# A change to a kernel

A Trainium2 kernel in raw Bass. Each change is traced through the code before it is run; then its result is given, and at the end why.

## The inputs

From the reference program:

~~~python
D_MODEL = 1024
BATCH = 1
SEQ = 256
DEPTH = 1
HEAD_DIM = 64
N_HEADS_DIL = 8
N_HEADS_MOBA = 8
N_HEADS_SELF = N_HEADS_DIL + N_HEADS_MOBA
DIL_WIDTH = N_HEADS_DIL * HEAD_DIM
MOBA_WIDTH = N_HEADS_MOBA * HEAD_DIM
MIX_WIDTH = DIL_WIDTH + MOBA_WIDTH
DILATION_PAIRS = ((128, 1), (512, 4), (2048, 16))
MOBA_BLOCK = 256
MOBA_TOPK = 3
MOBA_QCHUNK = 16
N_BUCKETS = 32
MAX_DISTANCE = 2048
N_MEM = 256
N_HEADS_MEM = 4
HEAD_DIM_MEM = D_MODEL // N_HEADS_MEM
D_FF = 2816
CONV_WIDTH = 3
EPS = 1e-6
NEG_INF = -1e30
DEPTH_2 = 2
GRID_W = 64
CTX_LEN = 256
N_Q_HEADS = 8
N_KV_HEADS = 2
GQA_GROUP = N_Q_HEADS // N_KV_HEADS
HEAD_DIM_2 = 128
ATTN_WIDTH = N_Q_HEADS * HEAD_DIM_2
KV_WIDTH = N_KV_HEADS * HEAD_DIM_2
ROPE_THETA = 10000.0
ROPE_FREQS = HEAD_DIM_2 // 4
Q_BLOCK = 128
ATTN_SCALE = 1.0 / math.sqrt(HEAD_DIM_2)
GMLP_WIDTH = D_MODEL
GMLP_GROUPS = 4
GMLP_GROUP_DIM = GMLP_WIDTH // GMLP_GROUPS
CHUNK = 128
CONV_WIDTH_2 = D_MODEL
CONV_KERNEL = 31
N_BRANCHES = 3
def setup_inputs(seed=0):
    out = dict(first_inputs(seed))
    for name, value in second_inputs(seed + 1).items():
        if name != "x":
            out[name + "_2"] = value
    return out
def setup_inputs(seed=0):
    import zlib
    import numpy as np
    out = dict(_drawn_inputs(seed))
    spreads = {}
    factors = {'g_out_dil': 4.975,
     'g_out_moba': 4.935,
     'g_cross': 8.0,
     'g_mem': 8.0,
     'g_ffn': 4.575,
     'conv_b': 6.783,
     'ctx_2': 2.95,
     'q_norm_g_2': 8.0,
     'k_norm_g_2': 8.0,
     'conv_b_2': 7.782,
     'conv_norm_b_2': 8.0}
    for name, (base, spread) in spreads.items():
        noise = np.random.default_rng([zlib.crc32(name.encode()), seed]).standard_normal(out[name].shape)
        drawn = base * np.exp(spread * noise) if base else spread * noise
        out[name] = __import__('jax').numpy.asarray(drawn.astype(out[name].dtype))
    for name, factor in factors.items():
        out[name] = (out[name] * factor).astype(out[name].dtype)
    return out
~~~

## The kernel

This version passes the check below. Parts that the changes do not touch are left out, as marked.

~~~python
import math
from contextlib import ExitStack
import numpy as np
import concourse.bass as bass
from concourse import mybir
F32 = mybir.dt.float32
F32R = mybir.dt.float32r
I32 = mybir.dt.int32
ALU = mybir.AluOpType
ACT = mybir.ActivationFunctionType
AX = mybir.AxisListType
P = 128
S = 256
D = 1024
KT = D // P
NQ = 4
NW = 512
EPS = 1e-6
# ... lines 19 to 23 left out
NT1 = FF1 // P
# ... lines 25 to 31 left out
LAYERS = 2
class Step:
    def __init__(self, kind, after=None, **args):
        self.kind, self.after = kind, after or {}
        self.of = args.get("of")
        self.l, self.s, self.h, self.g = args.get("l"), args.get("s"), args.get("h"), args.get("g")
        self.c, self.j, self.half = args.get("c"), args.get("j"), args.get("half")
        self.res, self.xn, self.src, self.dst = args.get("res"), args.get("xn"), args.get("src"), args.get("dst")
        self.slot, self.own, self.out = args.get("slot"), args.get("own"), args.get("out")
        self.scale, self.shift, self.imm, self.banks = (args.get(k) for k in ("scale", "shift", "imm", "banks"))
        self.ready, self.wait, self.tab, self.tk = (args.get(k) for k in ("ready", "wait", "tab", "tk"))
        self.rq, self.rk, self.gv, self.gu = (args.get(k) for k in ("rq", "rk", "gv", "gu"))
        self.job, self.taps, self.rb_free = (args.get(k) for k in ("job", "taps", "rb_free"))
        self.tap, self.last = args.get("tap"), args.get("last")
        self.po = args.get("po")
        self.gate, self.first = args.get("gate"), args.get("first")
        self.evac, self.w, self.n0, self.typ = (args.get(k) for k in ("evac", "w", "n0", "typ"))
        self.k0, self.nk, self.cols, self.units, self.aux = (args.get(k) for k in ("k0", "nk", "cols", "units", "aux"))
# ... lines 50 to 71 left out
def make_plan():
    jobs = []
    def job(evac, w, n0, typ, slot, k0=0, nk=KT, n=NW, ready=None, **args):
        units = [[0, 1], [2, 3], [4, 5], [6, 7]] if nk == 8 else [[0, 1], [2, 3], [4], [5]]
        jb = Step("job", evac=evac, w=w, n0=n0, typ=typ, slot=slot, k0=k0, nk=nk, cols=n, units=units,
                             ready=ready or {}, aux=[[], [], [], []], **args)
        jobs.append(jb)
        return jb
    def put(jb, q, kind, **args):
        p = Step(kind, **args)
        jb.aux[q].append(p)
        return p
# ... lines 84 to 87 left out
    def transposed(jb, q, src, slot, ready, scale=None, shift=None, imm=1.0, banks=(0, 1, 2, 3)):
        return put(jb, q, "T", src=src, slot=slot, scale=scale, shift=shift, imm=imm, banks=banks,
                   after={"pe": ready})
    ada = [dict(l=l, c=c) for l in range(LAYERS) for c in range(6 * D // NW)]
    n_ada = [0]
    def ada_job():
# ... lines 94 to 112 stand in the diff
    j_kb = job("cp", "w_in", 2048, "W", 0, ready=u, dst=("RA", 1))
    j_vb = job("cp", "w_in", 2560, "A", 0, ready=u, dst=("Yc", 1))
    a3 = ada_job()
    um = quarters(t_m)
    j_km0 = job("cp", "w_kv", 0, "W", 1, ready=um, dst=("TT", 0))
    j_km1 = job("cp", "w_kv", 512, "W", 1, ready=um, dst=("TT", 1))
    a4 = ada_job()
    j_vm0 = job("cp", "w_kv", 1024, "A", 1, ready=um, dst=("cres", 0))
    j_vm0.after = {"act": [("pn_xn", st_m, 1, 1)]}
    j_vm1 = job("cp", "w_kv", 1536, "A", 1, ready=um, dst=("cres", 1))
    hosts = [j_qb, j_kb, j_vb, a3, j_km0, j_km1, j_vm0, j_vm1]
    srcs = {0: [("cp_done", j_va, 1, 1)], 1: [("cp_done", j_vb, 1, 1)]}
    last = None
    for g in range(8):
        h = hosts[g]
        last = put(h, 0, "ba", g=g, ready=srcs[g // 4])
        put(h, 2, "baT", of=last)
# ... lines 130 to 137 stand in the diff
    y_ready = {0: [("yn_lo", None, 0, 1)], 2: [("yn_lo", None, 0, 2)]}
    j_o0 = job("res", "w_out", 0, "A", 2, ready=y_ready, res="x")
    ada_job()
    j_o1 = job("res", "w_out", 512, "A", 2, res="x")
    def cross_norm(col, jb, wait_job):
        st = put(jb, 0, "pn_stat", res="x", xn="RB",
                 after={"act": [("res_done", wait_job, 1, 1)], "dve": []})
        return transposed(jb, 2, "RB", 0, [("pn_xn", st, 1, 1)], scale=("C1", col))
    t_c = cross_norm(24, ada_job(), j_o1)
    j_q0 = job("cp", "w_q", 0, "W", 0, ready=quarters(t_c), dst=("qT", 0))
    j_q1 = job("cp", "w_q", 512, "W", 0, dst=("qT", 1))
    mh = [ada_job() for _ in range(5)]
    mas = []
    for h in range(HEADS_MEM):
        m = put(mh[h], 0, "ma", h=h, slot=1, ready=[("cp_done", j_q1, 1, 1)])
# ... lines 153 to 155 left out
    j_mo0 = job("res", "w_o", 0, "A", 1, ready={q: [("ma_lo", mas[q], 1, 1)] for q in range(4)}, res="x")
    j_mo1 = job("res", "w_o", 512, "A", 1, res="x")
    put(mh[4], 3, "ctx_load", after={"pool": [("ma_pv", mas[3], 1, 1)]})
    t_f = cross_norm(32, ada_job(), j_mo1)
    def gate_up(c):
        n = min(NW, FF1 - c * NW)
        slot = 1 + (c // 2) % 2
# ... lines 163 to 183 left out
    def prenorm(jb, q, jt, qt, l, s, which, xn, slot, wait=(), po=None):
        st = put(jb, q, "pn_stat", res=s, xn=xn, after={"act": wait, "dve": wait}, po=po)
# ... lines 186 to 190 left out
    def mixer(l, s, t_h, slots, tab=None, kvc=None):
# ... lines 192 to 216 left out
        ba, bg, co = pair(0, "attn", a_), pair(1, "gmlp", b_), pair(2, "conv", b_)
# ... lines 218 to 229 left out
        kv.after = {"act": [("gl_o", gg0, 1, 1)]}
        rk = put(q0, 0, "rk", of=kv, s=s, tab=tab)
        q0.after = {"act": [("rk_done", rk, 1, 1)]}
        tk = put(q1, 2, "tk", of=rk, own=own)
        rq0 = put(q1, 0, "rq", of=q0, s=s, tab=tab)
        q1.after = {"act": [("rq_done", rq0, 1, 1)]}
        tq0 = put(ga1, 0, "tq", of=rq0, banks=(0, 1))
        rq1 = put(gg1, 0, "rq", of=q1, s=s, tab=tab)
        ga1.after = {"act": [("tk_pe", tk, 1, 1)]}
        gg1.after = {"act": [("rq_done", rq1, 1, 1)]}
# ... lines 240 to 261 left out
        ba[0].ready = ba[1].ready = {q: [("at_lo", at[2 * q + 1], 1, 1)] for q in range(NQ)}
# ... lines 263 to 268 left out
        ba[0].after = {"dve": [("sp_done", sp, 1, 1)]}
# ... lines 270 to 295 left out
    def ffn(l, s, host, wait, slot, qs=(0, 1, 2)):
        po = put(host, qs[0], "po", res=s, wait=wait)
# ... lines 298 to 330 left out
    po_c = Step("po", res="c", wait=last_f2)
# ... lines 332 to 337 left out
    kvc = job("kv", "win1", K_OFF, "A", 0, ready=quarters(t_c1), own=0)
    tab = put(f2[6], 0, "tab", l=1, s="x")
    po = put(kvc, 0, "po", res="x", wait=f2[-1])
    t_next = prenorm(kvc, 1, kvc, 3, 1, "x", 0, "RB", 1, po=po)
    J, wo = mixer(1, "x", t_next, (1, 0, 2), tab, kvc)
    f10 = job("relu2", "ff11", 0, "W", 1, c=0, out=0)
    t = ffn(1, "x", f10, wo[1], 1, (0, 0, 0))
    f1, f2 = mlp_jobs(1, "x", t, (1, 0, 2), f10)
    tail = [Step("po", res="x", wait=f2[-1])]
    count = {}
    frees = dict(cp="cp_done", q="q_cp", kv="kv_cp", res="res_done", gelu="ge_out", glu_a="gl_a", glu_g="gl_th",
                 gate="ga_th", branch="br_out", relu2="r2_relu", acc0="ac_cp", acc="ac_add", accy="y_cp", ycp="y_cp",
                 cgate="cg_cp", up="up_mul", ada="ad_cp")
    bank = {}
    def number(x, kind):
        x.n = count.get(kind, 0)
        count[kind] = x.n + 1
    def use(p, banks, after):
        p.bank_free = {b: bank[b] for b in banks if b in bank}
        for b in banks:
# ... lines 358 to 364 stand in the diff
                p.free, gb_count = gb_reader, gb_count + 1
            elif k in ("final", "gv_norm"):
                p.gb = gb_count
                gb_reader = {"final": ("fin_x", None, 0, 1), "gv_norm": ("gn_done", p, 1, 1)}[k]
            elif k == "T":
# ... lines 370 to 372 left out
            elif k == "pp_c":
                use(p, (3,), ("pp_c4", None, 0, 1))
            elif k == "pp":
                use(p, (0,), ("pp_cols", None, 0, 1))
            elif k == "pp2":
                use(p, (0, 1, 2), ("pp_cols2", None, 0, 1))
            elif k == "toep":
                use(p, (3,), ("tp_r", None, 0, 1))
            elif k == "ba":
                use(p, (0, 1), ("ba_sb", p, 2, 2))
            elif k == "baT":
                use(p, (2, 3), ("ba_pt", p.of, 2, 2))
# ... lines 385 to 391 stand in the diff
                use(p, (1,), ("ma_pt", p.of, 1, 1))
            elif k == "maV":
                use(p, (2,), ("ma_lo", p.of, 1, 1))
            elif k == "modT":
                use(p, (3,), ("mf_c", p.of, 1, 1))
# ... lines 397 to 399 left out
            elif k == "tq":
                use(p, p.banks, ("tq_cp", p, 1, 1))
            elif k == "tk":
                use(p, (2,), ("tk_cp", p, 1, 1))
            elif k == "at":
                use(p, (0, 1), ("at_p", p, 2, 2))
            elif k == "atT":
                use(p, (2, 3), ("at_pt", p.of, 1, 1))
            elif k == "atV":
                use(p, (2,), ("at_lo", p.of, 1, 1))
# ... lines 410 to 440 left out
    for i, jb in enumerate(jobs):
        jb.i = i
        jb.two_back = jobs[i - 2] if i >= 2 else None
# ... lines 444 to 459 left out
def build(nc, A, out):
    jobs, tail = make_plan()
    with ExitStack() as ctx:
        def sb(name, shape, dt=F32):
            return ctx.enter_context(nc.sbuf_tensor(name, shape, dt))
        sem = {n: ctx.enter_context(nc.semaphore(n)) for n in SEMS}
# ... lines 466 to 475 left out
        res = {"x": sb("xres", [P, 2 * D]), "c": sb("cres", [P, 2 * D])}
        RA, RB = sb("RA", [P, 2 * D]), sb("RB", [P, 2 * D])
        qT = sb("qT", [P, 8 * S])
        kvb = sb("kvb", [P, 4, 2 * S])
        Pb, PTb = sb("Pb", [P, 2, 2 * S]), sb("PTb", [P, 4 * S])
        AB = sb("AB", [P, 4 * S])
        GLP = sb("GLP", [P, KT, S + 2 * PAD2])
# ... lines 483 to 485 left out
        ident, ones = sb("ident", [P, P]), sb("ones", [P, P])
        C1, C2, CW = sb("C1", [P, P]), sb("C2", [P, 88]), sb("CW", [P, LAYERS, TAPS2 * KT])
# ... lines 488 to 499 left out
        aps = ctx.enter_context(nc.psum_tensor("aps", [P, 4, NW], F32))
# ... lines 501 to 508 left out
        PR = Yc[:, 0:7 * P].rearrange("p (i c) -> p i c", i=7)
# ... lines 510 to 541 left out
            if len(p.banks) == 4:
                return 1
            return 1 if b in (0, 3) else 3
        block = ctx.enter_context(nc.Block())
        @block.sync
# ... lines 547 to 566 stand in the diff
                        sp.wait_ge(lo_done[q], jb.i)
                    sp.dma_start(part(raw, jb, q), weight(jb, q)).then_inc(loaded[q], 16)
            wait(sp, ev("po_x", tail[0], 2, 2))
            sp.dma_start(out[0].rearrange("(m p) d -> p m d", p=P), rows(res["x"])).then_inc(sem["out_st"], 16)
            sp.wait_ge(sem["out_st"], 16)
        @block.gpsimd
        def _(pool):
            def load(dst, src, name):
                pool.dma_start(dst, src).then_inc(sem[name], 16)
            pool.memset(ident[:], 0.0).then_inc(sem["ident_ready"], 1)
            pool.wait_ge(sem["ident_ready"], 1)
            pool.affine_select(out=ident[:], in_=ident[:], compare_op=ALU.not_equal, fill=1.0, base=0,
                               pattern=[[-1, P]], channel_multiplier=1).then_inc(sem["ident_ready"], 1)
            pool.memset(ones[:], 1.0 / D).then_inc(sem["ones_ready"], 1)
            pool.dma_start(tabT[:], A["rel_bias"].rearrange("h b -> b h"),
                           allow_slow_non_contiguous=True).then_inc(sem["rb_in"], 16)
            load(OH, A["onehot"], "rb_in")
            load(MSK, A["mask"], "rb_in")
# ... lines 585 to 595 left out
            def toep(p):
# ... lines 597 to 604 left out
            def ba(p):
# ... lines 606 to 609 left out
            def ctx_load(p):
                wait(pool, *p.after["pool"])
# ... lines 612 to 630 left out
            def gb(p):
                if p.free:
                    wait(pool, p.free)
# ... lines 634 to 646 left out
            def ws_load(p):
# ... lines 648 to 652 left out
                load(tiles(Pb[:, 0, :], 4), A["gmlp_ws"][p.l].rearrange("g p q -> p g q"), "ws_in")
            stages = dict(wsT=ws_load, toep=toep, ba=ba, ctx_load=ctx_load, modfin=modfin, modT=mod_t, gb=gb, tab=tab)
            for jb in jobs:
                for q in range(NQ):
                    for p in jb.aux[q]:
                        if p.kind in stages:
                            stages[p.kind](p)
                if jb.evac == "ada":
                    wait(pool, ev("ad_cp", jb))
                    pool.dma_start(mod_dram.ap()[jb.l, :, jb.n0:jb.n0 + NW], stage[:]).then_inc(sem["ad_st"], 16)
        @block.tensor
        def _(pe):
            mm = nc.tensor.matmul
            def free(p):
# ... lines 667 to 677 stand in the diff
                free(p)
                pe.wait_ge(sem["pr_in2"], 16 * 16)
                nc.tensor.transpose(aps[:, 0, 0:88], PR[0:88, 1, :], ident[0:88, 0:88])
                for i in range(4):
                    t = nc.tensor.transpose(aps[:, 1 + i // 2, 124 * (i % 2):124 * (i % 2) + 124], PR[0:124, 2 + i, :],
                                            ident[0:124, 0:124])
                t.then_inc(sem["pp_pe2"], 1)
            def toep(p):
                free(p)
                pe.wait_ge(sem["rb_in"], 48)
                mm(aps[0:HEADS1, 3, 0:384], tabT[:], OH, start=True, stop=True).then_inc(sem["tp_pe"], 1)
            def T(p):
                wait(pe, *p.after["pe"])
# ... lines 691 to 699 left out
            def ba(p):
                free(p)
                wait(pe, *p.ready)
# ... lines 703 to 709 left out
            def baT(p):
                free(p)
# ... lines 712 to 716 left out
            def baV(p):
                free(p)
                v = tiles(Yc[:, (p.of.g // 4) * 4 * S:(p.of.g // 4 + 1) * 4 * S], 2)
                for hh in range(2):
# ... lines 721 to 723 left out
                    mm(o, v[:, 0, h * HD1:(h + 1) * HD1], PTb[:, hh * 2 * S:hh * 2 * S + S], start=True, stop=False)
                    t = mm(o[:, P:S], v[:, 1, h * HD1:(h + 1) * HD1], PTb[:, hh * 2 * S + S:hh * 2 * S + S + P],
                           start=False, stop=True)
                t.then_inc(sem["ba_pv"], 1)
            def yn_sum(p):
                pe.wait_ge(sem["ones_ready"], 1)
# ... lines 730 to 736 stand in the diff
                wait(pe, *p.ready)
                for m in range(2):
                    for i in range(2):
                        k = 2 * p.h + i
                        t = mm(aps[:, 0, m * S:(m + 1) * S], qT[:, k * S + m * P:k * S + m * P + P],
                               kmT[:, k // 4, (k % 4) * S:(k % 4) * S + S], start=i == 0, stop=i == 1)
                t.then_inc(sem["ma_s"], 1)
            def maT(p):
                free(p)
# ... lines 746 to 751 left out
            def maV(p):
                free(p)
# ... lines 754 to 829 left out
            def diag_mm(p):
                free(p)
                wait(pe, ev("gl_o", p.job), ev("dg_ready", p.of))
# ... lines 833 to 845 left out
            def ln_var(p):
                free(p)
                wait(pe, ev("ln_sq", p.of))
                ln_sum(p, RB, 3).then_inc(sem["ln_vs"], 1)
            stages = dict(pp_c=pp_c, pp=pp, pp2=pp2, toep=toep, T=T, ba=ba, baT=baT, baV=baV, ynM=yn_sum, ma=ma, maT=maT, maV=maV,
                          modT=mod_t, tq=tq, tk=tk, at=at, atT=atT, atV=atV, spatial=spatial, wsT=ws_t,
                          diag_mm=diag_mm, ln_mu=ln_mu, ln_var=ln_var)
            def unit(jb, q):
                pe.wait_ge(lo_done[q], jb.i + 1)
                wait(pe, *jb.ready.get(q, []))
                if q == 0 and jb.two_back:
                    wait(pe, jb.two_back.free)
                o = psum_job(jb)
                ks = jb.units[q]
                for i, k in enumerate(ks):
                    first, last = q == 0 and i == 0, q == NQ - 1 and i == len(ks) - 1
                    if jb.typ == "C":
                        mm(o[:, 0:NW], chi[:, k, :], whi[:, q, i, :], start=first, stop=False)
                        t = mm(o[:, 0:NW], chi[:, k, :], wlo[:, q, i, :], start=False, stop=last)
                    elif jb.typ == "A":
                        for m in range(2):
                            om = o[:, m * NW:(m + 1) * NW]
                            ah, al = ohi[:, jb.slot, k, m * P:(m + 1) * P], olo[:, jb.slot, k, m * P:(m + 1) * P]
                            mm(om, ah, whi[:, q, i, :], start=first, stop=False)
                            mm(om, ah, wlo[:, q, i, :], start=False, stop=False)
                            t = mm(om, al, whi[:, q, i, :], start=False, stop=last)
                    else:
                        for n in range(jb.cols // P):
                            on = o[:, n * S:(n + 1) * S]
                            wh, wl = whi[:, q, i, n * P:(n + 1) * P], wlo[:, q, i, n * P:(n + 1) * P]
                            mm(on, wh, ohi[:, jb.slot, k, :], start=first and n % 2 == 0, stop=False, skip_group_check=True)
# ... lines 877 to 882 stand in the diff
                        if p.kind in stages:
                            stages[p.kind](p)
                    unit(jb, q)
# ... lines 886 to 891 stand in the diff
                ins.then_inc(sem["act_step"], 1)
                act.wait_ge(sem["act_step"], steps[0])
            def squares(src, junk, line, name):
                for m in range(2):
                    A_(junk[:, m, :], src[:, m, :], ACT.Square, accum_out=st[:, line, m:m + 1]).then_inc(sem[name], 1)
            def pn_stat(p):
                wait(act, *p.after["act"])
                x, junk = rows(res[p.res]), rows(flat[p.xn])
                for m in range(2):
                    if p.po:
                        wait(act, ev("po_x", p.po, 2, m + 1))
                    A_(junk[:, m, :], x[:, m, :], ACT.Square, accum_out=st[:, p.n % 2, m:m + 1]).then_inc(sem["pn_ss"], 1)
            def final(p):
                wait(act, *p.after["act"])
                squares(rows(res["x"]), rows(RB), 4, "fin_ss")
            def T(p):
                if p.scale:
                    wait(act, ("pp_cols", None, 0, 1) if p.scale[0] == "C1" else ("mf_c", None, 0, MODS[p.scale[1:3]] + 1))
                for b in p.banks:
                    wait(act, ev("t_pe", p, 4, b + 1))
                    if p.scale:
                        for i in range(2):
                            k = 2 * b + i
                            t = A_(ohi[:, p.slot, k, :], aps[:, b, i * S:(i + 1) * S], ACT.Identity,
                                   scale=column(p.scale, k), bias=column(p.shift, k) if p.shift else 0.0)
# ... lines 917 to 923 stand in the diff
                d0 = 16 + (p.n % 2) * 16
                for hh in range(2):
                    wait(act, ev("ba_nm", p, 2, hh + 1))
                    for m in range(2):
# ... lines 928 to 931 left out
            def baT(p):
# ... lines 933 to 937 left out
            def baV(p):
                wait(act, ev("ba_pv", p.of))
                A_(RB[:, p.of.g * S:(p.of.g + 1) * S], aps[:, 0, 0:S], ACT.Copy).then_inc(sem["ba_y"], 1)
            def yn_squares(p):
                y = RB[:, p.half * 4 * S:(p.half + 1) * 4 * S]
                act.wait_ge(sem["ba_y"], 4 * (p.half + 1))
# ... lines 944 to 947 left out
                A_(AB[:], y, ACT.Square).then_inc(sem["yn_sq"], 1)
            def yn_hi(p):
                y = RB[:, p.half * 4 * S:(p.half + 1) * 4 * S]
                act.wait_ge(sem["yn_y"], p.half + 1)
                A_(ohi[:, p.slot, 4 * p.half:4 * p.half + 4, :], tiles(y, 4), ACT.Copy).then_inc(sem["yn_hi"], 1)
            def ma(p):
# ... lines 954 to 966 left out
            def maV(p):
                wait(act, ev("ma_pv", p.of))
                A_(ohi[:, p.of.slot, 2 * p.of.h:2 * p.of.h + 2, :], tiles(bank(2), 2), ACT.Copy).then_inc(sem["ma_hi"], 1)
# ... lines 970 to 1005 left out
            def atH(p):
                wait(act, ev("at_pv", p.of))
                A_(ohi[:, p.of.slot, p.of.h, :], aps[:, 2, 0:S], ACT.Copy).then_inc(sem["at_hi"], 1)
# ... lines 1009 to 1011 left out
            def conv0(p):
                wait(act, ev("gl_o", p.job))
# ... lines 1014 to 1017 left out
            def diag(p):
# ... lines 1019 to 1021 left out
                for i in range(4):
                    t = A_(Pb[:, p.n % 2, i * P:(i + 1) * P], ident[:], ACT.Copy,
                           scale=CW[:, p.l, p.tap * KT + 4 + i:p.tap * KT + 5 + i])
                t.then_inc(sem["dg_ready"], 1)
            def ln_mu(p):
                wait(act, ev("ln_d", p), p.rb_free)
                A_(RB[:], Yc[:], ACT.Square).then_inc(sem["ln_sq"], 1)
            def ln_out(p):
                wait(act, ev("ln_n", p.of))
                half = slice(p.half * 4 * S, (p.half + 1) * 4 * S)
                for k in range(4 * p.half, 4 * p.half + 4):
                    y = Yc[:, k * S:(k + 1) * S]
                    t = A_(y, y, ACT.Identity, scale=C2[:, 44 * p.l + 16 + k:44 * p.l + 17 + k],
                           bias=C2[:, 44 * p.l + 24 + k:44 * p.l + 25 + k])
                link(t)
                A_(RB[:, half], Yc[:, half], ACT.Tanh, scale=0.5).then_inc(sem["ln_th"], 1)
# ... lines 1038 to 1044 stand in the diff
            def cp(jb, g):
                name, c = jb.dst
                if name == "cres":
                    t = A_(vm[:, :, c * NW:(c + 1) * NW], tiles(g, 2), ACT.Copy)
                elif name == "TT":
# ... lines 1050 to 1053 left out
            def q_rows(jb, g):
                A_(rows(RA)[:, :, jb.c * NW:(jb.c + 1) * NW], tiles(g, 2), ACT.Copy)
                A_(TT[:, 0, :], g, ACT.Square).then_inc(sem["q_cp"], 1)
            def kv_rows(jb, g):
                gt = tiles(g, 2)
                A_(tiles(AB[:, 0:2 * S], 2), gt[:, :, 0:S], ACT.Copy)
                A_(tiles(kvb[:, jb.own + 1, :], 2), gt[:, :, S:2 * S], ACT.Copy)
                A_(tiles(AB[:, 2 * S:4 * S], 2), gt[:, :, 0:S], ACT.Square).then_inc(sem["kv_cp"], 1)
            def gelu(jb, g):
                link(A_(TT[:, 0, :], g, ACT.Square))
                A_(TT[:, 0, :], TT[:, 0, :], ACT.Copy, scale=GELU_A * GELU_B, bias=GELU_A).then_inc(sem["ge_sq"], 1)
# ... lines 1065 to 1067 left out
            def glu_a(jb, g):
                A_(AB[:], g, ACT.Copy).then_inc(sem["gl_a"], 1)
            def glu_g(jb, g):
                A_(TT[:, 1, :], g, ACT.Tanh, scale=0.5).then_inc(sem["gl_th"], 1)
            def gate(jb, g):
                A_(AB[:] if jb.n % 2 == 0 else TT[:, 1, :], g, ACT.Tanh, scale=0.5).then_inc(sem["ga_th"], 1)
# ... lines 1074 to 1083 left out
            def acc0(jb, g):
                A_(rows(RB)[:, :, jb.j * NW:(jb.j + 1) * NW], tiles(g, 2), ACT.Copy).then_inc(sem["ac_cp"], 1)
# ... lines 1086 to 1097 left out
            def cgate(jb, g):
# ... lines 1099 to 1101 left out
                A_(GLP[:, 0:n, PAD2:PAD2 + S], tiles(g[:, 0:n * S], n), ACT.Copy).then_inc(sem["cg_cp"], 1)
            def cgate_tanh(jb, g):
                n = jb.cols // P
                wait(act, ev("cg_v", jb))
                A_(TT[:, 1, 0:n * S], Yc[:, 0:n * S], ACT.Tanh, scale=0.5).then_inc(sem["cg_t"], 1)
            def up(jb, g):
# ... lines 1108 to 1110 left out
                A_(ohi[:, jb.out, k:k + n, :], tiles(TT[:, 0, 0:n * S], n), ACT.Copy, scale=0.5).then_inc(sem["up_hi"], 1)
# ... lines 1112 to 1115 left out
            evacs = dict(cp=cp, q=q_rows, kv=kv_rows, gelu=gelu, glu_a=glu_a, glu_g=glu_g, gate=gate, relu2=relu2, acc0=acc0,
                         ycp=ycp, accy=accy, cgate=cgate, ada=ada)
            second = dict(gelu=gelu_tanh, relu2=relu2_hi, cgate=cgate_tanh, up=up)
            def split(jb, q):
                act.wait_ge(loaded[q], 16 * (jb.i + 1))
# ... lines 1121 to 1128 stand in the diff
                    break
                nxt = jobs[jb.i + 1] if jb.i + 1 < len(jobs) else None
                for q in range(NQ):
                    for p in jb.aux[q]:
                        if p.kind in stages and p.kind not in LATE:
                            stages[p.kind](p)
                    if q == NQ - 1 and jb.evac in evacs:
                        act.wait_ge(used[NQ - 1], jb.i + 1)
                        wait(act, *jb.after.get("act", []))
# ... lines 1138 to 1143 left out
                    for p in jb.aux[q]:
                        if p.kind in LATE:
                            stages[p.kind](p)
        @block.vector
        def _(dve):
            tt, ts, stt = nc.vector.tensor_tensor, nc.vector.tensor_scalar, nc.vector.scalar_tensor_tensor
            steps = [0]
            conv_ops = [0]
            def link(ins):
                steps[0] += 1
                ins.then_inc(sem["dve_step"], 1)
                dve.wait_ge(sem["dve_step"], steps[0])
# ... lines 1156 to 1172 left out
            def pn_stat(p):
                wait(dve, *p.after["dve"])
                if p.po:
                    wait(dve, ev("po_x", p.po, 2, 2))
# ... lines 1177 to 1181 left out
                t.then_inc(sem["pn_xn"], 1)
            def final(p):
                wait(dve, *p.after["dve"])
# ... lines 1185 to 1191 left out
            def po(p):
                wait(dve, p.wait.free)
# ... lines 1194 to 1201 left out
            def T(p):
                if p.scale:
                    wait(dve, ("pp_cols", None, 0, 1) if p.scale[0] == "C1" else ("mf_c", None, 0, MODS[p.scale[1:3]] + 1))
                for b in p.banks:
                    wait(dve, ev("t_hi", p, 4, b + 1))
                    o = olo[:, p.slot, 2 * b:2 * b + 2, :]
                    if p.shift:
                        for i in range(2):
                            k = 2 * b + i
                            t = ts(aps[:, b, i * S:(i + 1) * S], aps[:, b, i * S:(i + 1) * S], column(p.scale, k),
                                   column(p.shift, k), ALU.mult, ALU.add)
                        link(t)
                        t = tt(o, tiles(bank(b), 2), f32(ohi[:, p.slot, 2 * b:2 * b + 2, :]), ALU.subtract)
                    elif p.scale:
                        for i in range(2):
                            k = 2 * b + i
                            t = stt(olo[:, p.slot, k, :], aps[:, b, i * S:(i + 1) * S], column(p.scale, k),
                                    f32(ohi[:, p.slot, k, :]), ALU.mult, ALU.subtract)
# ... lines 1220 to 1226 stand in the diff
                c = csb[:, 1, :].rearrange("p (v k) -> p k v", v=2)
                link(nc.vector.tensor_copy(chi[:, :, 0:2], c))
                tt(chi[:, :, 2:4], c, f32(chi[:, :, 0:2]), ALU.subtract).then_inc(sem["pp_c4"], 1)
            def pp(p):
# ... lines 1231 to 1236 stand in the diff
                    t = ts(CW[:, l, :], aps[:, 1 + l, 0:TAPS2 * KT], 0.5, None, ALU.mult)
                t.then_inc(sem["pp_cols2"], 1)
            def toep(p):
                dve.wait_ge(sem["tp_pe"], 1)
                tt(TR, aps[0:HEADS1, 3, 0:384], MSK, ALU.add).then_inc(sem["tp_r"], 1)
            def ba(p):
# ... lines 1243 to 1258 left out
                for hh in range(2):
                    wait(dve, ev("ba_p", p, 2, hh + 1))
                    e = d0 + 8 + 2 * hh
                    link(nc.vector.reciprocal(den[:, e:e + 2], den[:, e - 4:e - 2]))
                    for m in range(2):
                        x = Pb[:, hh, 0:P] if m == 0 else Pb[:, hh, P:3 * P]
                        t = ts(x, x, den[:, e + m:e + m + 1], None, ALU.mult)
                    t.then_inc(sem["ba_pn"], 1)
            def yn_scale(p):
# ... lines 1268 to 1274 stand in the diff
                    t = stt(y, y, C1[:, 16 + k:17 + k], rs, ALU.mult, ALU.mult)
                t.then_inc(sem["yn_y"], 1)
            def yn_lo(p):
                wait(dve, ("yn_y", None, 0, p.half + 1), ("yn_hi", None, 0, p.half + 1))
                k = slice(4 * p.half, 4 * p.half + 4)
                tt(olo[:, p.slot, k, :], tiles(RB[:, p.half * 4 * S:(p.half + 1) * 4 * S], 4), f32(ohi[:, p.slot, k, :]),
                   ALU.subtract).then_inc(sem["yn_lo"], 1)
            def ma(p):
                d0 = (p.n % 2) * 8
                wait(dve, ev("ma_s", p))
                link(nc.vector.tensor_reduce(den[:, d0:d0 + 2], tiles(bank(0), 2), AX.X, ALU.max, negate=True))
                ts(den[:, d0 + 2:d0 + 4], den[:, d0:d0 + 2], HD_MEM ** -0.5, None, ALU.mult).then_inc(sem["ma_nm"], 1)
                wait(dve, ev("ma_p", p))
                link(nc.vector.reciprocal(den[:, d0 + 6:d0 + 8], den[:, d0 + 4:d0 + 6]))
                for m in range(2):
                    t = ts(Pb[:, m, 0:S], Pb[:, m, 0:S], den[:, d0 + 6 + m:d0 + 7 + m], None, ALU.mult)
# ... lines 1291 to 1310 left out
            def rope(p):
                wait(dve, p.free)
# ... lines 1313 to 1412 left out
            def ln_var(p):
                wait(dve, ev("ln_vs", p))
                x, r, t_ = PTb[:, 0:S], PTb[:, S:2 * S], PTb[:, 2 * S:3 * S]
                link(ts(x, aps[:, 3, 0:S], EPS, None, ALU.add))
# ... lines 1417 to 1419 left out
            def ln_out(p):
                half, ks = slice(p.half * 4 * S, (p.half + 1) * 4 * S), slice(4 * p.half, 4 * p.half + 4)
                wait(dve, ev("ln_th", p))
                stt(RB[:, half], RB[:, half], 1.0, Yc[:, half], ALU.add, ALU.mult).then_inc(sem["ln_r"], 1)
# ... lines 1424 to 1430 stand in the diff
            def res_add(jb, g):
                dve.wait_ge(used[NQ - 1], jb.i + 1)
                x = rows(res[jb.res])[:, :, jb.n0:jb.n0 + NW]
                if jb.n:
# ... lines 1435 to 1440 left out
            def gelu_out(jb, g):
                wait(dve, ev("ge_t", jb))
                stt(rows(flat[jb.dst[0]])[:, :, jb.dst[1] * NW:(jb.dst[1] + 1) * NW], tiles(TT[:, 1, :], 2), 1.0, tiles(g, 2),
                    ALU.add, ALU.mult).then_inc(sem["ge_out"], 1)
            def glu_g(jb, g):
                wait(dve, ev("gl_th", jb), ev("gl_a", jb.of))
                stt(GLP[:, 4 * jb.half:4 * jb.half + 4, PAD2:PAD2 + S], tiles(TT[:, 1, :], 4), 1.0, tiles(AB[:], 4), ALU.add,
# ... lines 1448 to 1506 left out
            def cgate_silu(jb, g):
                n = jb.cols // P
                wait(dve, ev("cg_t", jb), ev("cg_v", jb))
                stt(AB[:, 0:n * S], TT[:, 1, 0:n * S], 1.0, Yc[:, 0:n * S], ALU.add, ALU.mult).then_inc(sem["cg_s"], 1)
            def up(jb, g):
# ... lines 1512 to 1515 left out
                tt(t0, AB[:, 0:n * S], g[:, 0:n * S], ALU.mult).then_inc(sem["up_mul"], 1)
# ... lines 1517 to 1521 left out
                stt(olo[:, jb.out, k:k + n, :], tiles(t0, n), 0.5, f32(ohi[:, jb.out, k:k + n, :]), ALU.mult,
                    ALU.subtract).then_inc(sem["up_lo"], 1)
            evacs = dict(res=res_add, gelu=gelu, branch=branch, relu2=relu2, acc=acc, accy=accy, ycp=ycp, cgate=cgate, up=up)
            second = dict(gelu=gelu_out, relu2=relu2_lo, cgate=cgate_silu, up=up_lo, glu_g=glu_g)
# ... lines 1526 to 1536 stand in the diff
                    po(tail[0])
                    break
                nxt = jobs[jb.i + 1] if jb.i + 1 < len(jobs) else None
                for q in range(NQ):
                    for p in jb.aux[q]:
                        if p.kind in stages and p.kind not in LATE:
                            stages[p.kind](p)
                    if q == NQ - 1 and jb.evac in evacs:
                        wait(dve, *jb.after.get("dve", []))
# ... lines 1546 to 1550 left out
                    for p in jb.aux[q]:
                        if p.kind in LATE:
                            stages[p.kind](p)
FIRST = ["x", "mem", "w_in", "g_mix", "g_out_dil", "g_out_moba", "w_out", "rel_bias", "g_cross", "g_mem", "w_q_mem", "w_kv_mem",
         "w_o_mem", "g_ffn", "w_gate", "w_up", "conv_w", "conv_b", "w_down", "g_final"]
# ... lines 1556 to 1558 left out
def views(t):
    A = {k: t[k] for k in ("rel_bias", "g_final", "onehot", "mask", "cos2", "sinpm")}
    for k in ("x", "mem", "w_in", "g_mix", "g_out_dil", "g_out_moba", "w_out", "g_cross", "g_mem", "g_ffn", "w_gate", "w_up",
              "conv_w", "conv_b", "w_down"):
        A[k] = t[k][0]
# ... lines 1564 to 1567 left out
        A[k] = t[k + "_2"]
# ... lines 1569 to 1585 left out
~~~

## The check

Each version is built for the chip and then run in the instruction-level simulator with its race detector on. The run must end, and the outputs must be finite and agree with the reference within bounds. A version can fail by a data race, a semaphore race, a deadlock, NaN or inf, wrong values, a read of memory that it has not written, or a refusal by the build. The simulator fills memory that was never written with NaN and refuses most reads of bytes that still belong to an earlier tile.

## Change 1, to the kernel above

~~~diff
--- before.py
+++ after.py
@@ -94,19 +94,21 @@
         a = ada[n_ada[0]]
         n_ada[0] += 1
         return job("ada", f"ada{a['l']}", a["c"] * NW, "C", None, l=a["l"], c=a["c"], ready={0: [("pp_c4", None, 0, 1)]})
-    a0 = ada_job()
-    put(a0, 0, "pp_c")
-    st_x = put(a0, 0, "pn_stat", res="x", xn="RB", after={"act": [("x_in", None, 0, 16)], "dve": [("x_in", None, 0, 16)]})
-    put(a0, 2, "pp")
-    t_x = transposed(a0, 3, "RB", 0, [("pn_xn", st_x, 1, 1)], scale=("C1", 0))
+    j_qa = job("cp", "w_in", 0, "W", 0, dst=("qT", 0))
+    st_x = put(j_qa, 0, "pn_stat", res="x", xn="RB", after={"act": [("x_in", None, 0, 16)], "dve": [("x_in", None, 0, 16)]})
+    put(j_qa, 0, "pp")
+    t_x = transposed(j_qa, 0, "RB", 0, [("pn_xn", st_x, 1, 1)], scale=("C1", 0))
     u = quarters(t_x)
-    j_qa = job("cp", "w_in", 0, "W", 0, ready=u, dst=("qT", 0))
-    st_m = put(j_qa, 0, "pn_stat", res="c", xn="RA", after={"act": [("m_in", None, 0, 16)], "dve": [("m_in", None, 0, 16)]})
-    put(j_qa, 1, "toep")
-    t_m = transposed(j_qa, 3, "RA", 1, [("pn_xn", st_m, 1, 1)], scale=("C1", 8))
+    j_qa.ready = u
+    j_qa.first, j_qa.aux[0] = [j_qa.aux[0][:1], [], j_qa.aux[0][1:], []], []
+    put(j_qa, 1, "pp_c")
     j_ka = job("cp", "w_in", 512, "W", 0, ready=u, dst=("qT", 1))
-    put(j_ka, 2, "pp2")
+    st_m = put(j_ka, 0, "pn_stat", res="c", xn="RA", after={"act": [("m_in", None, 0, 16)], "dve": [("m_in", None, 0, 16)]})
+    put(j_ka, 1, "toep")
+    t_m = transposed(j_ka, 3, "RA", 1, [("pn_xn", st_m, 1, 1)], scale=("C1", 8))
+    ada_job()
     j_va = job("cp", "w_in", 1024, "A", 0, ready=u, dst=("Yc", 0))
+    put(j_va, 1, "pp2")
     j_va.after = {"act": [("pp_cols2", None, 0, 1)]}
     j_qb = job("cp", "w_in", 1536, "W", 0, ready=u, dst=("RA", 0))
     j_qb.after = {"act": [("t_pe", t_m, 4, 4)]}
@@ -130,8 +132,8 @@
         put(h, 3, "baV", of=last)
     a5 = ada_job()
     put(j_km1, 1, "ynS", half=0)
-    put(a4, 0, "ynM", half=0)
-    put(j_vm0, 1, "ynL", slot=2, half=0)
+    put(j_vm0, 1, "ynM", half=0)
+    put(j_vm1, 1, "ynL", slot=2, half=0)
     put(a5, 0, "ynS", half=1)
     put(a5, 2, "ynM", half=1)
     put(a5, 3, "ynL", slot=2, half=1)
@@ -358,7 +360,7 @@
             bank[b] = after
     gb_reader, gb_count, conv_ops = None, 0, 0
     for jb in jobs + [None]:
-        for p in ([x for q in jb.aux for x in q] if jb else tail):
+        for p in ([x for q in (jb.first if jb is jobs[0] else []) + jb.aux for x in q] if jb else tail):
             number(p, p.kind)
             k = p.kind
             if k == "gb":
@@ -385,7 +387,7 @@
             elif k == "baV":
                 use(p, (0,), ("ba_y", p.of, 1, 1))
             elif k == "ynM":
-                use(p, (2,), ("yn_y", None, 0, p.half + 1))
+                use(p, (1,), ("yn_y", None, 0, p.half + 1))
             elif k == "ma":
                 use(p, (0,), ("ma_p", p, 1, 1))
             elif k == "maT":
@@ -547,20 +549,11 @@
         def _(sp):
             def load(dst, src, name):
                 sp.dma_start(dst, src).then_inc(sem[name], 16)
-            def small_loads():
-                r = 0
-                for name in ("g_mix", "g_mem", "g_out_dil", "g_out_moba", "g_cross", "g_ffn", "conv_b"):
-                    n = A[name].shape[0] // P
-                    load(PR[r:r + n, 0, :], A[name].rearrange("(k p) -> k p", p=P), "pr_in")
-                    r += n
-                load(PR[r:r + 3 * NT1, 0, :], A["conv_w"].rearrange("t (k p) -> (t k) p", p=P), "pr_in")
             load(PR[0:8, 6, :], A["c"][0].rearrange("(k p) -> k p", p=P), "c_in")
             load(PR[8:16, 6, :], A["c_ctx"].rearrange("(k p) -> k p", p=P), "c_in")
             load(rows(res["x"]), A["x"].rearrange("(m p) d -> p m d", p=P), "x_in")
             for jb in jobs:
                 if jb.i == 1:
-                    small_loads()
-                if jb.i == 2:
                     load(rows(res["c"]), A["mem"].rearrange("(m p) d -> p m d", p=P), "m_in")
                 for q in range(NQ):
                     if jb.i:
@@ -667,11 +660,12 @@
                 for e in p.bank_free.values():
                     wait(pe, e)
             def pp_c(p):
-                pe.wait_ge(sem["ident_ready"], 2)
+                free(p)
                 pe.wait_ge(sem["c_in"], 32)
                 nc.tensor.transpose(aps[:, 3, 0:16], PR[0:16, 6, :], ident[0:16, 0:16]).then_inc(sem["pp_pc"], 1)
             def pp(p):
                 free(p)
+                pe.wait_ge(sem["ident_ready"], 2)
                 pe.wait_ge(sem["pr_in"], 16 * 8)
                 nc.tensor.transpose(aps[:, 0, 0:P], PR[:, 0, :], ident[:]).then_inc(sem["pp_pe"], 1)
             def pp2(p):
@@ -730,7 +724,7 @@
                 pe.wait_ge(sem["yn_sq"], p.half + 1)
                 free(p)
                 for k in range(4):
-                    t = mm(aps[:, 2, 0:S], ones[:], AB[:, k * S:(k + 1) * S], start=k == 0, stop=k == 3)
+                    t = mm(aps[:, 1, 0:S], ones[:], AB[:, k * S:(k + 1) * S], start=k == 0, stop=k == 3)
                 t.then_inc(sem["yn_ss"], 1)
             def ma(p):
                 free(p)
@@ -877,6 +871,8 @@
                             mm(on, wh, olo[:, jb.slot, k, :], start=False, stop=False, skip_group_check=True)
                             t = mm(on, wl, ohi[:, jb.slot, k, :], start=False, stop=last, skip_group_check=True)
                 t.then_inc(used[q], 1)
+            for p in jobs[0].first[2]:
+                stages[p.kind](p)
             for jb in jobs:
                 for q in range(NQ):
                     for p in jb.aux[q]:
@@ -886,6 +882,12 @@
         @block.scalar
         def _(act):
             A_ = nc.scalar.activation
+            r = 0
+            for name in ("g_mix", "g_mem", "g_out_dil", "g_out_moba", "g_cross", "g_ffn", "conv_b"):
+                n = A[name].shape[0] // P
+                act.dma_start(PR[r:r + n, 0, :], A[name].rearrange("(k p) -> k p", p=P)).then_inc(sem["pr_in"], 16)
+                r += n
+            act.dma_start(PR[r:r + 3 * NT1, 0, :], A["conv_w"].rearrange("t (k p) -> (t k) p", p=P)).then_inc(sem["pr_in"], 16)
             steps = [0]
             def link(ins):
                 steps[0] += 1
@@ -917,7 +919,7 @@
                     else:
                         t = A_(ohi[:, p.slot, 2 * b:2 * b + 2, :], tiles(bank(b), 2), ACT.Copy, scale=p.imm)
                     t.then_inc(sem["t_hi"], t_step(p, b))
-            def tanh_c():
+            def pp_c(p):
                 act.wait_ge(sem["pp_pc"], 1)
                 A_(csb[:, 0, :], aps[:, 3, 0:16], ACT.Tanh, scale=0.5).then_inc(sem["pp_th"], 1)
             def ba(p):
@@ -1038,7 +1040,7 @@
                 wait(act, ev("ln_r", p))
                 A_(ohi[:, p.slot, 4 * p.half:4 * p.half + 4, :], tiles(RB[:, half], 4), ACT.Copy,
                    scale=0.5).then_inc(sem["ln_hi"], 1)
-            stages = dict(pn_stat=pn_stat, final=final, T=T, ba=ba, baT=baT, baV=baV, ynS=yn_squares, ynL=yn_hi, ma=ma,
+            stages = dict(pn_stat=pn_stat, final=final, T=T, pp_c=pp_c, ba=ba, baT=baT, baV=baV, ynS=yn_squares, ynL=yn_hi, ma=ma,
                           maT=maT, maV=maV, wsT=wsT_, tq=tq, tk=tk, atE=atE, atS=atS, atT=atT, atH=atH, gv_sq=gv_sq,
                           conv0=conv0, diag=diag, ln_mu=ln_mu, ln_out=ln_out)
             LATE = ("conv0", "diag")
@@ -1121,8 +1123,10 @@
                 if jb.i:
                     act.wait_ge(used[q], jb.i)
                 A_(part(whi, jb, q), part(raw, jb, q), ACT.Copy).then_inc(hi_done[q], 1)
-            tanh_c()
             for q in range(NQ):
+                for p in jobs[0].first[q]:
+                    if p.kind in stages:
+                        stages[p.kind](p)
                 split(jobs[0], q)
             for jb in jobs + [None]:
                 if jb is None:
@@ -1220,7 +1224,7 @@
                     else:
                         t = stt(o, tiles(bank(b), 2), p.imm, f32(ohi[:, p.slot, 2 * b:2 * b + 2, :]), ALU.mult, ALU.subtract)
                     t.then_inc(sem["t_lo"], t_step(p, b))
-            def silu_c():
+            def pp_c(p):
                 dve.wait_ge(sem["pp_th"], 1)
                 link(stt(csb[:, 1, :], csb[:, 0, :], 1.0, aps[:, 3, 0:16], ALU.add, ALU.mult))
                 link(ts(csb[:, 1, :], csb[:, 1, :], 0.5, None, ALU.mult))
@@ -1231,6 +1235,7 @@
                 dve.wait_ge(sem["pp_pe"], 1)
                 nc.vector.tensor_copy(C1[:], aps[:, 0, 0:P]).then_inc(sem["pp_cols"], 1)
             def pp2(p):
+                link(nc.vector.memset(GLP[:, :, :].rearrange("p a b -> p (a b)"), 0.0))
                 dve.wait_ge(sem["pp_pe2"], 1)
                 nc.vector.tensor_copy(C2[:], aps[:, 0, 0:88])
                 for l in range(LAYERS):
@@ -1268,7 +1273,7 @@
                 rs, x, t_ = GB[:, 0:S], GB[:, S:2 * S], GB[:, 2 * S:3 * S]
                 dve.wait_ge(sem["yn_ss"], p.half + 1)
                 dve.wait_ge(sem["tp_st"], 16)
-                link(ts(x, aps[:, 2, 0:S], 2.0, EPS, ALU.mult, ALU.add))
+                link(ts(x, aps[:, 1, 0:S], 2.0, EPS, ALU.mult, ALU.add))
                 rsqrt(rs, x, t_)
                 for k in range(4 * p.half, 4 * p.half + 4):
                     y = RB[:, k * S:(k + 1) * S]
@@ -1424,7 +1429,7 @@
                 wait(dve, ev("ln_hi", p))
                 stt(olo[:, p.slot, ks, :], tiles(RB[:, half], 4), 0.5, f32(ohi[:, p.slot, ks, :]), ALU.mult,
                     ALU.subtract).then_inc(sem["ln_lo"], 1)
-            stages = dict(pn_stat=pn_stat, final=final, po=po, T=T, pp=pp, pp2=pp2, toep=toep, ba=ba, ynM=yn_scale, ynL=yn_lo, ma=ma,
+            stages = dict(pn_stat=pn_stat, final=final, po=po, T=T, pp_c=pp_c, pp=pp, pp2=pp2, toep=toep, ba=ba, ynM=yn_scale, ynL=yn_lo, ma=ma,
                           maV=maV, modfin=modfin, modT=mod_t, rope=rope, rq=rq, rk=rk, at=at, atR=atR, atL=atL, gv_norm=gv_norm, spatial=spatial,
                           conv=conv, diag_add=diag_add, ln_mu=ln_mu, ln_var=ln_var, ln_out=ln_out)
             LATE = ("conv", "ynM", "diag_add", "rq", "rk", "gv_norm", "final")
@@ -1526,11 +1531,11 @@
             def split(jb, q):
                 dve.wait_ge(hi_done[q], jb.i + 1)
                 tt(part(wlo, jb, q), part(raw, jb, q), f32(part(whi, jb, q)), ALU.subtract).then_inc(lo_done[q], 1)
-            link(nc.vector.memset(GLP[:, :, :].rearrange("p a b -> p (a b)"), 0.0))
             link(nc.vector.memset(MF[:, :, :].rearrange("p a b -> p (a b)"), 1.0))
             link(nc.vector.memset(chi[:, :, :].rearrange("p a b -> p (a b)").bitcast(F32), 0.0))
-            silu_c()
             for q in range(NQ):
+                for p in jobs[0].first[q]:
+                    stages[p.kind](p)
                 split(jobs[0], q)
             for jb in jobs + [None]:
                 if jb is None:
~~~

### Trace

1. The hunks, in order.
 - Plan head: job 0 was an ada job and is now `j_qa`. Job 1 is `j_ka`, job 2 the first ada job, job 3 `j_va`. `pn_stat`, `pp` and `T` for x go to `j_qa.first`; `pp_c` to job 0 q1; mem `pn_stat`, `toep` and `t_m` to job 1; `pp2` to job 3 q1.
 - `ynM` half 0 moves from a4 q0 to `j_vm0` q1, and `ynL` half 0 from `j_vm0` q1 to `j_vm1` q1.
 - Numbering: the `first` lists are prepended for job 0.
 - `ynM` changes from `aps` bank 2 to bank 1, in the plan, in PE and in DVE.
 - SP: the small loads leave, and `mem` is loaded at job 1.
 - PE: `pp_c` gains `free` and loses the `ident_ready` wait, which `pp` gains. `first[2]` runs before the job loop.
 - ACT: it issues the eight `pr_in` DMAs first. `tanh_c` becomes stage `pp_c`, and `first` runs around the splits.
 - DVE: `silu_c` becomes stage `pp_c`, the GLP memset moves into `pp2`, and `first` runs around the splits.

2. Contents of `first`. `aux[0]` receives pn_stat, pp, T in that order. The slice gives first = [[pn_stat], [], [pp, T], []] and leaves `aux[0]` empty. `pp_c` is put afterwards, into `aux[1]`. Is every kind known to its engine? PE runs `first[2]` unguarded, and `pp` and `T` are in its dict. DVE runs all unguarded, and `pn_stat`, `pp`, `T` are in its dict. ACT guards with `if p.kind in stages`, which skips `pp`. Closed.

3. Start-up order by hand. ACT: 8 DMAs, pn_stat x, split 0, split 1, T, split 2, split 3. DVE: two memsets, pn_stat x, split 0, split 1, pp, T, split 2, split 3. PE: pp, T, then job 0. ACT pn_stat waits x_in 16, loaded by SP with nothing before it that waits. DVE pn_stat gives `pn_xn`. PE pp waits ident_ready 2 (Pool) and pr_in 128. PE T waits bank 0 free at `pp_cols`, which DVE pp gives after split 1, and split 1 needs only `hi_done` from ACT split 1, which precedes ACT T. ACT T then waits `pp_cols` and `t_pe`; DVE T waits `t_hi`. No cycle.

4. The pr_in count. Seven gain and bias loads plus `conv_w` make 8 × 16 = 128, equal to `16 * 8`. Rows: 8+8+4+4+8+8 = 40, conv_b 22, conv_w 66, total 128, so `PR[:, 0, :]` is whole. The wait is for the total, so the Trainium skill's DMA page warning, that several DMAs in flight on one semaphore fill each other's count, does not bite. A plain DMA issued from ACT is legal there as well.

5. `pp_c` without its ident wait. PE runs `pp` first in its own stream, and that holds `pe.wait_ge(sem["ident_ready"], 2)`, so the wait is already met. Bank 3: plan numbering sees T (banks 0..3) before `pp_c`, so `free(p)` waits for T's last release before the transpose writes bank 3. ACT T has read it by then, because DVE T follows `t_hi`. ACT pp_c waits pp_pc and DVE pp_c waits pp_th. `toep` in job 1 q1 takes bank 3 after `pp_c4`.

6. Can job 0 q1 deadlock? PE does unit(0,0), then pp_c, then unit(0,1). unit(0,0) needs lo_done[0] = 1 and quarter 0 of `t_x`, both produced before the main loops of ACT and DVE. Any split of job 1 q0 on ACT waits used[0] ≥ 1, given by unit(0,0). ACT then meets pp_c and waits there for PE's `pp_pc`; PE's pp_c needs only `c_in` and the release of bank 3 by `t_x`, both from before the main loops. Good.

7. Job 2 (ada) waits `pp_c4` ≥ 1, incremented during job 0. Its `two_back` is `j_qa`, whose `free` is `cp_done`, incremented by the ACT evacuation of job 0. `chi` is zeroed at DVE start and filled by pp_c before `pp_c4`. Pool now meets toep (job 1) before the ada store (job 2); toep needs only `tp_r` from DVE job 1, so Pool does not block the chain. The total of ada jobs is unchanged, so `ad_cp`/`ad_st` counts agree by the time of the modulation stages.

8. `mem`. SP issues it at job 1 before any job 1 wait. The only new reader is pn_stat m in job 1 q0, which waits m_in 16. RA as its `xn` is rewritten by `j_qb` (job 4) only after `t_pe` of `t_m` reaches 4, and `t_m` in job 1 q3 comes before. `t_m` needs banks 0..3: bank 0 to 2 from t_x, bank 3 from toep at `tp_r`, done by DVE in q1.

9. `pp2` and PR in Yc. PE pp2 in job 3 q1 needs banks 0..2 released by `t_m`'s DVE part in job 1. ACT evacuates `j_va` into Yc at q3 after `pp_cols2`. PE reads of PR by pp and pp_c precede pp2 in PE order, and the Trainium skill says matmuls complete in program order. So the overwrite of rows 0 and 6 of PR is covered as well.

10. The GLP memset. Could a GLP writer come before job 3? The printed writers are glu_g and cgate, both far later; `pp_cols2` follows the memset in DVE order, and `link` waits for it. Whether some hidden view such as the bias tiles lies in GLP is in the left-out lines 501 to 541. The old start-up memset had no wait against Pool's initial loads into OH and MSK, so those cannot lie there in a race-free passing code; also `yn_scale` waits `tp_st` for GB, which places TR elsewhere. Nothing printed fails.

11. `ynM` half 0 in `j_vm0` q1. PE: ba(6) at q0 takes banks 0, 1; ynM waits bank 1 at `ba_sb` of g 6, count 2; baT(6) takes 2, 3; baV(6) takes 0; ba(7) in vm1 q0 waits `yn_y` ≥ 1 for bank 1. DVE runs ynM in the LATE loop of vm0 q1, reads `aps[:, 1, 0:S]`, and increments yn_y after the scaling, before anything of ba(7). PE ynM needs yn_sq 1 from ACT in km1 q1. No cycle and no bank 1 collision: ba's printed later work is on Pb.

12. Buffers of the longer interval. AB now holds the squares from km1 q1 to vm0 q1. Rewriting is ynS half 1 in a5 q0. Its guard against PE's read falls in left-out lines 944 to 947. Independently, ynS half 1 waits `ba_y` ≥ 8, which needs PE's baV(7), issued after ynM half 0 on PE; matmuls complete in order, so AB is free. RB: ynM scales groups 0..3 while baV writes groups 6 and 7, disjoint.

13. `ynL` half 0 in vm1 q1 waits yn_y 1 and yn_hi 1, and precedes half 1 in a5 q3. `y_ready` counts 1 and 2 still hold. Half 1 of ynM takes bank 1 after ba_sb of g 7, and the cross-norm T then waits `yn_y` 2 there. All three bank constants changed together.

14. Weighing. No fault follows from the printed lines. The riskiest new access is ynM in bank 1 between ba(6) and ba(7), closed by `use(p, (1,), ("yn_y", None, 0, p.half + 1))` with `free(p)`. Residual risk is in unseen aliases of GLP. The forecast is that the version passes.

Verdict before the run: it passes the check (chance of passing: 84 in 100).

### Result

The version passed the check.

## Why change 1 passed

A near version failed with a data race:

~~~text
PsumBankConflict: PSUM bank conflict (core 0): PE WRITE(aps) and the earlier Activation READ(aps) both use PSUM bank 7, partitions 0-31, and nothing orders them: the earlier instruction is Activation instruction #20 and engine PE is only synchronized with Activation instructions through #14.
Prior Instruction I-15064 : ACT Activation out=[dt.float32r@ohi_set+1792:[[6144, 128], [1, 256]]] in=[dt.float32@aps_set+1792:[[2048, 128], [1, 256]], 0, dt.float32@C1_set+7:[[128, 128], [1, 1]], 0] func=ActivationFunctionType.Identity  update:S[t_hi]++1
[cut]
~~~

From that version to this one:

~~~diff
--- before.py
+++ after.py
@@ -661,5 +661,5 @@
                     wait(pe, e)
             def pp_c(p):
-                pe.wait_ge(sem["ident_ready"], 2)
+                free(p)
                 pe.wait_ge(sem["c_in"], 32)
                 nc.tensor.transpose(aps[:, 3, 0:16], PR[0:16, 6, :], ident[0:16, 0:16]).then_inc(sem["pp_pc"], 1)
~~~

The place that could most easily have broken is `aps` bank 3. In the new order PE runs `pp`, then `T` for x over banks 0 to 3, then `pp_c`, whose transpose writes `aps[:, 3, 0:16]`. ACT `T` reads bank 3 with `ACT.Identity` and scale column 7, and DVE `T` reads it after `t_hi`. In the kernel before the change `pp_c` came first on PE, ahead of any other use of the bank, so it needed no bank wait.

The line that keeps the new order right is `free(p)` in PE's `pp_c`. The numbering loop now puts `jobs[0].first` ahead of the rest, so `bank_free` for bank 3 holds the release of that `T`.

The near version had `pe.wait_ge(sem["ident_ready"], 2)` there instead. Its message names a PE write against an earlier Activation read of PSUM bank 7, partitions 0-31, with output from `ohi_set+1792` and scale `C1_set+7`, which is quarter 3 of that `T`. PE was synchronized with Activation only through #14, the read being #20. The message cuts off the PE instruction; that it is `pp_c` follows from the single differing line. The rule is the message's, and the Trainium skill's PSUM page agrees: two engines on one bank and quadrant must be ordered. The dropped wait is covered, since `pp` waits `ident_ready` 2 earlier on PE.

The trace in hindsight. The forecast was right. Step 5 decided it: `free(p)` waits for the release by `T` of bank 3 before the transpose writes. The recounts hold: 8 loads of 16 give 128, and 8+8+4+4+8+8+22+66 is 128 rows. Step 10 rested on left-out lines for views that might lie in GLP, and step 12 left the guard of `AB` to left-out lines while giving `ba_y` 8 as a second reason. The pass settles in the simulator the doubt over GLP and the absence of a deadlock; it settles nothing about the chip.

To carry over. When a PSUM user that used to be first on its bank is moved behind another user, check that it now waits for that user's last reader on every engine, and that the plan numbers the two in the order in which PE issues them.
